# A change to a kernel

A Trainium2 kernel in raw Bass. Each change is traced through the code before it is run; then its result is given, and at the end why.

## The inputs

From the reference program:

~~~python
D_MODEL = 2048
BATCH = 1
SEQ = 256
DEPTH = 1
DEC_BATCH = 8
DEC_SEQ = 1
PAST_LEN = 2048
PAGE_SIZE = 128
A_HEADS = 12
A_HD = 64
A_W = A_HEADS * A_HD
BRANCHES = ((128, 1), (512, 4), (2048, 16))
MAX_WIN = max(w for w, _ in BRANCHES)
A_SCALE = A_HD ** -0.5
NUM_BUCKETS = 32
MAX_DISTANCE = MAX_WIN
POOL_WINDOWS = (2, 4, 8, 16)
POOL_G = len(POOL_WINDOWS)
POOL_W = D_MODEL - A_W
POOL_C = POOL_W // POOL_G
POOL_HIST = max(POOL_WINDOWS) - 1
IN_W = 3 * A_W + POOL_W
N_MEM = 256
X_HEADS = 4
X_HD = 128
X_W = X_HEADS * X_HD
X_SCALE = X_HD ** -0.5
N_GROUPS = 4
E_PER_GROUP = 8
N_EXPERTS = N_GROUPS * E_PER_GROUP
TOP_K = 2
D_EXPERT = 512
MOE_BLOCK = 128
EPS = 1e-6
kernel_name = "hymba_dilated_pool_hmoe_step"
~~~

The reference program's inputs, by name, type and shape:

~~~text
x_prompt: float32 [1, 256, 2048]
x_sample: float32 [8, 1, 2048]
cache_win_k: float32 [1, 8, 2048, 12, 64]
cache_win_v: float32 [1, 8, 2048, 12, 64]
state_pool: float32 [1, 8, 15, 1280]
cache_mem_k: float32 [1, 8, 256, 4, 128]
cache_mem_v: float32 [1, 8, 256, 4, 128]
mem_prompt: float32 [1, 256, 2048]
rel_bias: float32 [32, 12]
norm_mix_g: float32 [1, 2048]
w_in: float32 [1, 2048, 3584]
q_norm_g: float32 [1, 64]
k_norm_g: float32 [1, 64]
pool_w: float32 [1, 4, 320, 320]
pool_scale: float32 [1, 1280]
w_out: float32 [1, 2048, 2048]
norm_cross_g: float32 [1, 2048]
norm_mem_g: float32 [1, 2048]
w_cq: float32 [1, 2048, 512]
w_ck: float32 [1, 2048, 512]
w_cv: float32 [1, 2048, 512]
cq_norm_g: float32 [1, 128]
ck_norm_g: float32 [1, 128]
w_co: float32 [1, 512, 2048]
norm_ffn_g: float32 [1, 2048]
w_rg: float32 [1, 2048, 4]
b_rg: float32 [1, 4]
w_re: float32 [1, 2048, 32]
b_re: float32 [1, 32]
w_e_gate: float32 [1, 32, 2048, 512]
w_e_up: float32 [1, 32, 2048, 512]
w_e_down: float32 [1, 32, 512, 2048]
~~~

## The kernel

This version passes the check below. Parts that the changes do not touch are left out, as marked.

~~~python
from contextlib import ExitStack
import math
import numpy as np
import concourse.bass as bass
from concourse import mybir
F32 = mybir.dt.float32
I32 = mybir.dt.int32
U32 = mybir.dt.uint32
ALU = mybir.AluOpType
ACT = mybir.ActivationFunctionType
AX = mybir.AxisListType
P = 128
D = 2048
KT = D // P
SEQ = 256
PT = SEQ // P
NB = 8
TOK = SEQ + NB
H, HD = 12, 64
AW = H * HD
POOL_WINDOWS = (2, 4, 8, 16)
PG, PC = 4, 320
# ... lines 23 to 26 left out
WB = 2048
NM = 256
# ... lines 29 to 31 left out
NE = NG * EG
# ... lines 33 to 35 left out
BLK = 32
# ... lines 37 to 42 stand in the diff
    exact = NBUCKET // 2
    ratio = np.log(np.maximum(n, 1) / exact) / np.log(MAXD / exact)
# ... lines 45 to 50 left out
        mult = sum(1 for w, s in BRANCHES if 0 <= d <= w and d % s == 0)
# ... lines 52 to 61 left out
VG = 3
VC = AW // VG
# ... lines 64 to 67 left out
UC = PAD + SEQ
# ... lines 69 to 75 stand in the diff
for _k, _w in CONST_W.items():
# ... lines 77 to 79 left out
def constants():
    c = np.zeros((P, CONST_N), np.float32)
    def part(name):
# ... lines 83 to 89 stand in the diff
    m[:, NE:2 * NE] = BLK * np.arange(NE)
# ... lines 91 to 99 left out
    for g in range(VG):
        for b in range(NB):
            for hh in range(4):
                part("hmask")[32 * g + 4 * b + hh, HD * hh:HD * hh + HD] = 1.0
                part("sel")[32 * g + 4 * b + hh, NB * g + b] = 1.0
# ... lines 105 to 114 stand in the diff
           + ["kT"] * KT + ["qsum"] * 3 + ["xturn", "qsum", "xval"] + ["xturn"] * 2 + ["xval", "xsturn", "xturn", "xval", "xsvals",
# ... lines 116 to 118 left out
def hybrid_decoder_layer(nc, a):
    with ExitStack() as ctx:
        def sem(name):
# ... lines 122 to 128 stand in the diff
        hreg = sb("hreg", [P, KT * TOK])
        Z = sb("Z", [P, 12576])
        qkm = sb("qkm", [P, 4096])
        ident = sb("ident", [P, P])
        tri = sb("tri", [P, P])
        ones = sb("ones", [P, P])
        s_in = sb("s_in", [P, 3, 2, P])
        psm = sb("psm", [P, 2, NDEC])
        moec = sb("moec", [P, 2 * NE + 3 + OVB + BLK])
        poolsc = sb("poolsc", [P, PG, NB])
        corr = sb("corr", [P, NCORR])
        sel = sb("sel", [P, VG * NB])
        gT = sb("gT", [P, NGAIN])
        gE = sb("gE", [P, KT])
        gqk = sb("gqk", [P, 2, HD])
        gck = sb("gck", [P, 1, XD])
        st = sb("st", [P, 160])
# ... lines 146 to 153 left out
        slot2 = ring[:, 2, :]
        xraw = Z[:, 0:3 * D].rearrange("p (t n) -> p t n", t=3)
# ... lines 156 to 158 left out
        hmT = slot2[:, 0:KT * NM].rearrange("p (k t) -> p k t", k=KT)
# ... lines 160 to 169 stand in the diff
        sq = qkm[:, 1536:1536 + 2 * AW]
        mkT = qkm[:, H * SEQ:].rearrange("p (h m) -> p h m", h=XH)
        mv = Z[:, 9728:10752].rearrange("p (t n) -> p t n", t=2)
        mk = Z[:, 10752:11776].rearrange("p (t n) -> p t n", t=2)
# ... lines 174 to 193 left out
        hmask = qkm[:, 0:VC]
        masked = s_in[:].rearrange("p a b c -> p (a b c)")[:, 0:VC]
        CK, CV, IN0 = 0, 1, 2
        POOLW = IN0 + NCH
        WOUT = POOLW + 1
        CQ, CO = WOUT + 4, WOUT + 5
# ... lines 200 to 230 left out
        xn = Z[:, 3 * D:6 * D].rearrange("p (t n) -> p t n", t=3)
        LT = wr[:].rearrange("p k n -> p (k n)")[0:36, 0:TOK]
# ... lines 233 to 239 stand in the diff
        eq = rt[:, 512:704].rearrange("p (s t j) -> p s t j", s=2, t=3)
# ... lines 241 to 244 left out
        over_cols = rt2[0:NE, 480:480 + NE]
        down1 = [r.rearrange("p (k n) -> p k n", k=2) for r in (qkm[:, :], hreg[:, 0:4096])]
        pb = [ctx.enter_context(nc.psum_tensor(f"pb{i}", [P, 512], F32)) for i in range(8)]
# ... lines 248 to 250 left out
        ck_landed = [sem(f"ck_landed{i}") for i in range(4)]
# ... lines 252 to 257 stand in the diff
        squared, mean_ready, root_ready = sem("squared"), sem("mean_ready"), sem("root_ready")
# ... lines 259 to 261 left out
        brow_stored, bias_landed = sem("brow_stored"), sem("bias_landed")
# ... lines 263 to 275 left out
        wq_scaled = sem("wq_scaled")
# ... lines 277 to 282 left out
        xn_ready, over_done = sem("xn_ready"), sem("over_done")
        wr_scaled = sem("wr_scaled")
        router_landed = sem("router_landed")
# ... lines 286 to 300 stand in the diff
        quarter_landed = sem("quarter_landed")
        LAST_LANDED = [16, 16, 16, 16 * (NE - 1)]
        cdr = a["const"]
        def cc(name, p=P):
            lo, hi = CONST_AT[name]
            return cdr[0:p, lo:hi]
# ... lines 307 to 323 stand in the diff
                eng.wait_ge(a_filled, a_at("u", 4 * (i - IN0 - 4) + 1))
            elif i == POOLW:
                eng.wait_ge(a_filled, a_at("map", UT - 1))
            elif i < CQ:
                eng.wait_ge(v_filled, v_at("out", 4 * (i - WOUT) + 3))
            elif i == CQ:
                eng.wait_ge(v_filled, v_at("cq", 3))
# ... lines 331 to 338 left out
        def _(sp):
            def big(i):
                if i >= 2:
                    piece_used(sp, i - 2)
                dst = wk(i)
                if IN0 <= i < POOLW:
                    n = i - IN0
                    src = a["w_in"][0][:, 512 * n:512 * n + 512].rearrange("(k p) n -> p k n", p=P)
                elif i == POOLW:
                    dst, src = pw, a["pool_w"][0].rearrange("g c d -> (g c) d").rearrange("(k p) d -> p k d", p=P)
                elif WOUT <= i < CQ:
                    n = i - WOUT
                    src = a["w_out"][0][:, 512 * n:512 * n + 512].rearrange("(k p) n -> p k n", p=P)
                else:
                    src = a[{CV: "w_cv", CQ: "w_cq", CO: "w_co"}[i]][0]
# ... lines 354 to 360 stand in the diff
            for j in range(4):
                sp.dma_start(wk(CK)[:, 4 * j:4 * j + 4], wck[:, 4 * j:4 * j + 4]).then_inc(ck_landed[j], 16)
            for t in range(2):
                sp.dma_start(xraw[:, t], a["x_prompt"][0, P * t:P * t + P]).then_inc(x_landed[t], 16)
            sp.dma_start(xraw[0:NB, 2], a["x_sample"][:, 0]).then_inc(x_landed[2], 16)
            big(CV)
            for w, lo, n in (("w_rg", 0, NG), ("w_re", NG, NE)):
# ... lines 368 to 380 stand in the diff
            sp.dma_start(a["mem_v_prompt"][0, 0].rearrange("(t p) h e -> p t (h e)", p=P), mv).then_inc(mem_stored, 16)
# ... lines 382 to 409 left out
            def gate_up(i, e, half):
                for m in range(2):
                    w = a[("w_e_gate", "w_e_up")[m]][0]
                    src = w[e] if isinstance(i, int) else w[bass.ds(e, 1)].rearrange("o k n -> (o k) n")
                    sp.dma_start(ring[:, half, 4096 * m:4096 * m + 4096].rearrange("p (k n) -> p k n", k=8),
                                 src.rearrange("(p k) n -> p k n", k=KT)[:, 8 * half:8 * half + 8, :])\
                        .then_inc(gu_landed[half], 16)
            def gate_up_quarter(e, half, q, landed):
                k, at = 8 * half + 4 * q, 2048 * q
                for m in range(2):
                    src = a[("w_e_gate", "w_e_up")[m]][0][e].rearrange("(p k) n -> p k n", k=KT)
                    sp.dma_start(ring[:, half, 4096 * m + at:4096 * m + at + 2048].rearrange("p (k n) -> p k n", k=4),
# ... lines 422 to 428 stand in the diff
                    sp.wait_ge(gu_used[half], i)
# ... lines 430 to 436 stand in the diff
            down(0, 0)
            sp.wait_ge(a_filled, a_at("xval", 3))
            sp.dma_start(down1[0], w1[:, 0:2]).then_inc(dn1_landed, 16)
            piece_used(sp, CO)
            gate_up(0, 0, 1)
            sp.dma_start(down1[1], w1[:, 2:4]).then_inc(dn1_landed, 16)
            for half in range(2):
                for q in range(2):
                    sp.wait_ge(*((gu_used[half], 1) if q else (first_quarter, half + 1)))
# ... lines 446 to 450 left out
            sp.wait_ge(gu_used[1], NE - 1)
# ... lines 452 to 458 stand in the diff
            sp.wait_ge(slots_ready, 1)
            n_over = sp.value_load(ov_i[0:1, OVB:OVB + 1], min_val=0, max_val=OVB)
# ... lines 461 to 475 left out
        def _(pool):
# ... lines 477 to 482 left out
            def key_rows(b):
# ... lines 484 to 487 left out
                pool.dma_start(qrep[:, b % 2], qs_dram[b:b + 1, :].to_broadcast([P, AW])).then_inc(key_landed[b % 2], 16)
# ... lines 489 to 492 left out
            def memory_rows(kv, b, buf, landed):
# ... lines 494 to 500 stand in the diff
            for i in range(4):
                pool.dma_start(rbs[0:NBUCKET, i, 0:H], a["rel_bias"]).then_inc(const_landed, 16)
            for i, g in enumerate(("q_norm_g", "k_norm_g")):
                pool.dma_start(gqk[:, i, :], a[g].to_broadcast([P, HD])).then_inc(const_landed, 16)
# ... lines 505 to 510 stand in the diff
            key_rows(0)
# ... lines 512 to 514 left out
            pool.wait_ge(a_freed, a_at("sin", 4))
# ... lines 516 to 538 left out
        def _(pe):
# ... lines 540 to 542 left out
            def vbank(name):
                nonlocal nv
                if nv >= 4:
                    pe.wait_ge(v_freed, nv - 3)
                assert nv >= len(V_ORDER) or V_ORDER[nv] == name, (nv, name, V_ORDER[nv])
                nv += 1
                return VB[(nv - 1) % 4]
            def abank(name):
                nonlocal na
                if na >= 4:
                    pe.wait_ge(a_freed, na - 3)
                assert A_ORDER[na] == name, (na, name, A_ORDER[na])
                na += 1
                return AB[(na - 1) % 4]
# ... lines 557 to 559 left out
            def project(xt, w, tile, bk, filled, n=512):
                for k in range(KT):
                    last = mm(bk[:, 0:n], xt[:, k, tile * P:tile * P + P], w[:, k, 0:n], start=(k == 0), stop=(k == KT - 1))
                last.then_inc(filled, 1)
# ... lines 564 to 580 left out
            def memory_keys(tile, bk, filled):
                for k in range(KT):
                    if k % 4 == 0:
                        pe.wait_ge(ck_landed[k // 4], 16)
                    if k % 2 == 0:
                        pe.wait_ge(v_freed, v_at("mem", k // 2))
                    last = mm(bk[:, :], hmT[:, k, tile * P:tile * P + P], wk(CK)[:, k, :], start=(k == 0), stop=(k == KT - 1))
# ... lines 588 to 600 stand in the diff
            mm(bk[0:H, 0:384], rb[0:33], ohp[0:33, :], start=True, stop=True).then_inc(v_filled, 1)
            bk = vbank("bias")
            mm(bk[:, 0:NDEC], rbs[0:33].rearrange("p i h -> p (i h)"), ohs[0:33, :], start=True, stop=True)\
                .then_inc(v_filled, 1)
            pe.wait_ge(diag_ready, 1)
            bk = vbank("scale")
            for t in range(3):
# ... lines 608 to 615 stand in the diff
                bk = abank("mk")
# ... lines 617 to 620 left out
                last.then_inc(a_filled, 1)
            pe.wait_ge(h_ready, KT)
            for n in range(5):
                width = 512 if n < 4 else 256
                piece_landed(pe, IN0 + n)
# ... lines 626 to 636 stand in the diff
                    piece_landed(pe, IN0 + 4 + c // 4)
                w = wk(IN0 + 4 + c // 4)[:, :, P * (c % 4):P * (c % 4) + P]
# ... lines 639 to 641 left out
                last.then_inc(a_filled, 1)
# ... lines 643 to 765 left out
            for b in range(1, NB):
                for _ in range(2 if b in (3, 4, 6) else 1):
                    pool_map(kt)
# ... lines 769 to 779 stand in the diff
                w = wk(WOUT + o // 4)[:, :, P * (o % 4):P * (o % 4) + P]
                bk = vbank("out")
# ... lines 782 to 787 stand in the diff
                last.then_inc(v_filled, 1)
# ... lines 789 to 791 left out
                bk = abank("kT")
# ... lines 793 to 802 stand in the diff
                if KT - 1 in ks:
                    last.then_inc(v_filled, 1)
# ... lines 805 to 928 left out
            mm(bk[:, 0:96], tri[:], pairs, start=False, stop=True).then_inc(v_filled, 1)
            keep_busy(9)
            all_emptied()
            pe.wait_ge(xn_ready, 12)
            pe.wait_ge(back_copied, 12)
# ... lines 934 to 951 stand in the diff
                    n = P if t < 2 else NB
                    last = nc.tensor.transpose(pb[2][:, P * t:P * t + n], gw[0:n, t].rearrange("p c j -> p (c j)"), ident[0:n, 0:n])
                last.then_inc(gt_filled, 1)
# ... lines 955 to 982 left out
            def expert(i, last_of_all=False):
                first = isinstance(i, int) and i == 0
# ... lines 985 to 988 left out
                for half in range(2):
                    in_two = second or last_of_all and half == 1
                    whole = (gu_landed[half], 32 * (i + 1))
                    pe.wait_ge(*((second_landed[half], 32) if second else (quarter_landed, 32) if in_two else whole))
                    w = ring[:, half, :].rearrange("p (m k n) -> p m k n", m=2, k=8)
                    for k8 in range(8):
                        if in_two and k8 == 4:
# ... lines 996 to 1025 stand in the diff
                    w = [down1[f // 2][:, f % 2] for f in range(4)]
                else:
                    pe.wait_ge(dn_landed, 16 * i)
                for f in range(4):
                    for c in range(4):
                        last = mm(pb[3][32 * c:32 * c + 32, :], aT[:, 32 * f:32 * f + 32], w[f][:, 512 * c:512 * c + 512],
# ... lines 1032 to 1041 stand in the diff
                expert(i)
# ... lines 1043 to 1072 left out
        def _(act):
            na = nroot = nsq = 0
            copy = nc.scalar.copy
            def filled(name):
                nonlocal na
                assert A_ORDER[na] == name, (na, name, A_ORDER[na])
                na += 1
                act.wait_ge(a_filled, na)
                return AB[(na - 1) % 4]
            def freed(ins):
                ins.then_inc(a_freed, 1)
            parts = 0
            def cache_part(n=1):
                nonlocal parts
                for _ in range(n):
                    b, kv, q = parts // 8, parts // 4 % 2, parts % 4
                    parts += 1
                    src = a[("cache_win_k", "cache_win_v")[kv]][0, b, 1:WB].rearrange("s h e -> s (h e)")
                    dst = a[("win_k_sample", "win_v_sample")[kv]][0, b, 0:WB - 1].rearrange("s h e -> s (h e)")
                    if q == 3:
                        act.dma_start(dst[2032:WB - 1], src[2032:WB - 1]).then_inc(copied, 16)
                    r = slice(512 * q, 512 * q + 512 if q < 3 else 2032)
                    act.dma_start(dst[r].rearrange("(j e) n -> e j n", e=16), src[r].rearrange("(j e) n -> e j n", e=16))\
                        .then_inc(copied, 16)
# ... lines 1097 to 1119 left out
            for t in range(3):
                n = P if t < 2 else NB
                act.wait_ge(x_landed[t], 16)
# ... lines 1123 to 1126 left out
            freed(nc.scalar.mul(mk[:, 0, :], filled("ck")[:, :], st[:, 21:22]))
# ... lines 1128 to 1134 stand in the diff
            for t in range(2):
# ... lines 1136 to 1142 stand in the diff
            cache_part(2)
            for n in range(5):
                width = 512 if n < 4 else 256
                if n == 3:
                    act.wait_ge(a_freed, na)
                    act.wait_ge(v_freed, v_at("in", 2))
                    for done, t in enumerate((2, 0, 1)):
                        if done:
# ... lines 1151 to 1162 stand in the diff
                    cache_part(2 if j == 7 else 1)
# ... lines 1164 to 1178 left out
            def turned(p):
                for i in range(2):
                    freed(copy(prT(i), filled("turn")[:, 0:384]))
            def value(p):
                freed(copy(mix(p)[:, 0:SEQ], filled("val")[:, 0:SEQ]))
            channels(0)
            for s in range(2):
                for pair in range(0, PAIRS, 2):
                    freed(copy(qkT[:, s, pair:pair + 2, :].rearrange("p j t -> p (j t)"), filled("qk")[:, :]))
            channels(1)
# ... lines 1189 to 1301 left out
            def rows_back(j):
# ... lines 1303 to 1310 stand in the diff
                        copy(x3s[32 * j:32 * j + NB, :], pb[5 + t][32 * j:32 * j + NB, :]).then_inc(back_copied, 1)
# ... lines 1312 to 1319 left out
            copy(LT, pb[4][0:36, 0:TOK]).then_inc(logits_copied, 1)
# ... lines 1321 to 1323 left out
            act.wait_ge(exp_in, 1)
# ... lines 1325 to 1348 stand in the diff
            with act.If(n_over > 0):
# ... lines 1350 to 1361 left out
        def _(dve):
# ... lines 1363 to 1365 left out
            def filled(name=None):
                nonlocal nv
                assert name is None or V_ORDER[nv] == name, (nv, name, V_ORDER[nv])
                nv += 1
                dve.wait_ge(v_filled, nv)
                return VB[(nv - 1) % 4]
            def freed(ins):
                ins.then_inc(v_freed, 1)
# ... lines 1374 to 1428 left out
            for t in range(3):
                last = V.tensor_scalar(dg[:, t, :], ident[:], st[:, 9 + t:10 + t], None, ALU.mult)
# ... lines 1431 to 1437 stand in the diff
            dve.wait_ge(v_freed, nv)
            dve.wait_ge(a_freed, a_at("x", KT - 1))
            scaled_rows(0)
# ... lines 1441 to 1449 stand in the diff
            def project(n, width=512):
                freed(V.tensor_copy(z[:, 1, 512 * n:512 * n + width], filled("in")[:, 0:width]))
            def sample_scores(b):
                key_ready(dve, b)
                rows = kbuf[b % 2]
# ... lines 1455 to 1465 stand in the diff
                head_norm(z, t, P if t < 2 else NB, 2 * H, HD, sq, gqk, qk_normed)
# ... lines 1467 to 1493 left out
            def pool_sums(tiles, levels, only_last=None):
                j0, n = tiles[0], len(tiles)
                link(TT(S0[:, 0:n, 1:UC], uT[:, j0:j0 + n, 1:UC], uT[:, j0:j0 + n, 0:UC - 1], ALU.add))
                for lv in range(1, levels):
                    src, dst = (S0, S1) if lv % 2 else (S1, S0)
# ... lines 1499 to 1502 left out
            def pool_mean(g, r, n, j, i, tiles):
# ... lines 1504 to 1506 left out
                link(TT(s[:, :, 0:w - 1], s[:, :, 0:w - 1], corr[r:r + n, lo:lo + w - 1].unsqueeze(1).to_broadcast([n, tiles, w - 1]), ALU.mult))
# ... lines 1508 to 1513 stand in the diff
                sample_scores(p + 3)
                normalise(p)
                if p == 4:
                    dve.wait_ge(a_freed, a_at("u", 2))
                    dve.wait_ge(a_filled, a_at("uout", 0))
# ... lines 1519 to 1571 left out
            for o in range(KT):
                freed(TT(xT[:, o, :], filled("out")[:, 0:TOK], xT[:, o, :], ALU.add))
                if o == 2:
                    dve.wait_ge(a_filled, a_at("sel"))
                    V.memset(q_flat, 0.0)
# ... lines 1577 to 1587 stand in the diff
                bk = VB[(v_at("cq", h) - 1) % 4]
                dve.wait_ge(a_freed, a_at("qsum", h))
# ... lines 1590 to 1736 left out
            def blocks_over():
# ... lines 1738 to 1741 left out
                link(V.tensor_reduce(cm2[0:NE, 0, :], c2[0:NE, 0, :], AX.X, ALU.add))
# ... lines 1743 to 1749 stand in the diff
                link(TT(cmp, cmp, moec[:, NE:2 * NE], ALU.subtract))
# ... lines 1751 to 1764 left out
            def choose(i):
# ... lines 1766 to 1772 left out
                if not (isinstance(i, int) and i == 0):
                    V.tensor_tensor(pick, eq[:, 0], eq[:, 1], ALU.add).then_inc(picked, 1)
                    dve.wait_ge(picked, i + 1)
                    V.tensor_tensor(pick, pick, st[:, 9:12].unsqueeze(2).to_broadcast([P, 3, BLK]), ALU.mult).then_inc(pick_ready, 1)
                V.tensor_scalar(slots[:], slots[:], -float(BLK), None, ALU.add).then_inc(slots_moved, 1)
            def weigh(i):
                V.tensor_tensor(eqg, eq, gates[:].unsqueeze(3).to_broadcast([P, 2, 3, BLK]), ALU.mult).then_inc(eqg_ready, 1)
                dve.wait_ge(eqg_ready, i + 1)
# ... lines 1781 to 1789 stand in the diff
                if t == 2:
# ... lines 1791 to 1794 left out
                last.then_inc(y_added, 1)
# ... lines 1796 to 1804 left out
            def expert(i, last_of_all=False):
                first = isinstance(i, int) and i == 0
# ... lines 1807 to 1817 left out
# ... lines 1818 to 1832 stand in the diff
                expert(i)
# ... lines 1834 to 1863 left out
~~~

## The check

Each version is built for the chip and then run in the instruction-level simulator with its race detector on. The run must end, and the outputs must be finite and agree with the reference within bounds. A version can fail by a data race, a semaphore race, a deadlock, NaN or inf, wrong values, a read of memory that it has not written, or a refusal by the build. The simulator fills memory that was never written with NaN and refuses most reads of bytes that still belong to an earlier tile.

## Change 1, to the kernel above

~~~diff
--- before.py
+++ after.py
@@ -37,6 +37,7 @@
 OVB = 2 * TOK // BLK
 NBLK = NE + OVB
 NBUCKET, MAXD = 32, 2048
+REPS = 32
 BRANCHES = ((128, 1), (512, 4), (2048, 16))
 def bucket(dist):
     n = np.asarray(dist, dtype=np.int64)
@@ -69,7 +70,7 @@
 NGAIN = 4 * KT + UT + 1
 CORR = [(g, sum(w - 1 for w in POOL_WINDOWS[:g]), w - 1) for g, w in enumerate(POOL_WINDOWS)]
 NCORR = sum(n for _, _, n in CORR)
-CONST_W = dict(ident=P, tri=P, moe=NE + NE + 3 + OVB + BLK, corr=NCORR, pools=PG * NB, flip=P, hmask=VC, sel=VG * NB,
+CONST_W = dict(ident=P, tri=P, moe=NE + NE + 3 + OVB + BLK, corr=NCORR, pools=PG * NB, hmask=VC, sel=VG * NB,
                ohp=384, ohs=NDEC)
 CONST_AT = {}
 _at = 0
@@ -83,7 +84,6 @@
         a, b = CONST_AT[name]
         return c[:, a:b]
     part("ident")[:] = np.eye(P)
-    part("flip")[:] = np.eye(P)[::-1]
     part("tri")[:] = np.triu(np.ones((P, P)), 1)
     m = part("moe")
     m[:, NE - NG:NE] = NG - np.arange(NG)
@@ -105,10 +105,10 @@
     part("ohp")[0:NBUCKET + 1] = bias_columns([255 - v for v in range(384)])
     part("ohs")[0:NBUCKET + 1] = bias_columns(DEC_DIST)
     return c
-V_ORDER = (["mem"] * 8 + ["gains"] + ["ck"] + ["bias"] * 2 + ["scale"] + ["cv", "in", "in"] + ["flip"] * 6 + ["in"] * 3
+V_ORDER = (["mem"] * 8 + ["gains"] + ["ck"] + ["bias"] * 2 + ["scale"] + ["cv"] * 2 + ["in"] * 5
            + ["score"] * 12 + ["sscore"] * 2 + ["state", "svals"] + ["out"] * KT + ["cq"] * 3 + ["xscore"] * 2 + ["cq"] + ["xscore"] * 2
            + ["xsscore", "ssum", "logits", "pos"])
-A_ORDER = (["ck"] + ["x"] * 16 + ["cv"] + ["mk"] * 2 + ["in", "sin"] * 5
+A_ORDER = (["ck"] + ["x"] * 16 + ["mk"] * 2 + ["in", "sin"] * 5
            + ["u"] + ["qk"] * 6 + ["u", "u"] + ["turn"] * 2 + ["u", "uout", "val"] + ["turn"] * 2
            + ["u", "val"] + ["turn"] * 2 + ["u", "uout", "val"] + ["turn"] * 2 + ["u", "val"] + ["turn"] * 2
            + ["u", "val"] + ["turn"] * 2 + ["u", "uout", "val"] + ["sturn"] * 2 + ["u", "uout"] + ["map"] * UT + ["sel"]
@@ -122,7 +122,7 @@
             return ctx.enter_context(nc.semaphore(name))
         def sb(name, shape, dt=F32):
             return ctx.enter_context(nc.sbuf_tensor(name, shape, dt))
-        bias_dram = nc.dram_tensor("bias_rows", (H, 384), F32, kind="Internal").ap()
+        bias_dram = nc.dram_tensor("bias_rows", (H, REPS, 384), F32, kind="Internal").ap()
         qs_dram = nc.dram_tensor("sample_queries", (NB, AW), F32, kind="Internal").ap()
         ring = sb("ring", [P, 3, 8192])
         xT = sb("xT", [P, KT, TOK])
@@ -160,10 +160,7 @@
         rb = psm[:, 0, 0:H]
         rbs = psm[:, 0, 16:144].rearrange("p (i h) -> p i h", i=4)
         bias = slot2[:, 4608:4608 + H * SEQ].rearrange("p (h j) -> p h j", h=H)
-        bias_flat = slot2[:, 4608:4608 + H * SEQ]
         biasS = slot2[:, 7680:7680 + NDEC]
-        flip = slot2[:, 8192 - P:8192]
-        hankel = qkm[:, 0:H * SEQ]
         ohp = qkm[:, 0:384]
         ohs = qkm[:, 384:384 + NDEC]
         brow = qkm[:, 768:768 + 384]
@@ -233,7 +230,7 @@
         xfree = xT[:].rearrange("p k t -> p (k t)")
         rt = xfree[:, 0:1600]
         xe = xfree[:, 1600:2112]
-        XT = xfree[:, 2112:2624].rearrange("p (j s) -> p j s", j=4)
+        XT = xfree[:, 2112:2624].rearrange("p (k s) -> p k s", k=KT)
         ge, gd, gr, hid, aT = (xfree[:, 2624 + 128 * i:2752 + 128 * i] for i in range(5))
         GT = xfree[:, 3264:3264 + TOK]
         yo = rt[:, 0:512]
@@ -252,6 +249,7 @@
         x_landed = [sem(f"x_landed{i}") for i in range(3)]
         mem_landed = [sem("mem_landed0"), sem("mem_landed1")]
         w_landed = [sem("w_landed0"), sem("w_landed1")]
+        cq_landed = [sem(f"cq_landed{i}") for i in range(4)]
         v_filled, v_freed = sem("v_filled"), sem("v_freed")
         a_filled, a_freed = sem("a_filled"), sem("a_freed")
         dve_seq = sem("dve_seq")
@@ -286,15 +284,15 @@
         exp_in, exp_out = sem("exp_in"), sem("exp_out")
         pairs_ready, over_cols_ready, over_filled = sem("pairs_ready"), sem("over_cols_ready"), sem("over_filled")
         slots_ready = sem("slots_ready")
-        pick_ready, xe_filled, xe_ready = sem("pick_ready"), sem("xe_filled"), sem("xe_ready")
+        pick_ready, xe_filled, xe_turned = sem("pick_ready"), sem("xe_filled"), sem("xe_turned")
         eq_ready, picked, slots_moved, eqg_ready = sem("eq_ready"), sem("picked"), sem("slots_moved"), sem("eqg_ready")
         gw_ready, gt_filled, gt_ready = sem("gw_ready"), sem("gt_filled"), sem("gt_ready")
         gu_landed, gu_used = [sem("gu_landed0"), sem("gu_landed1")], [sem("gu_used0"), sem("gu_used1")]
         first_quarter, second_landed = sem("first_quarter"), [sem("second_landed0"), sem("second_landed1")]
         dn_landed, dn1_landed, dn_used = sem("dn_landed"), sem("dn1_landed"), sem("dn_used")
-        xt_filled, xt_ready = sem("xt_filled"), sem("xt_ready")
+        xt_ready = sem("xt_ready")
         gate_exp, hid_seq, hid_ready = sem("gate_exp"), sem("hid_seq"), sem("hid_ready")
-        hidT_filled, hidT_ready = sem("hidT_filled"), sem("hidT_ready")
+        hidT_ready = sem("hidT_ready")
         yo_ready, y_filled, y_added = sem("yo_ready"), sem("y_filled"), sem("y_added")
         x_final, out_filled = sem("x_final"), sem("out_filled")
         last_landed = [sem(f"last_landed{i}") for i in range(3)] + [dn_landed]
@@ -307,17 +305,17 @@
         def wk(i):
             return ring[:, i % 2, :].rearrange("p (k n) -> p k n", k=KT)
         def piece_landed(eng, i):
-            assert i != CK
+            assert i not in (CK, CQ)
             eng.wait_ge(w_landed[i % 2], 16 * (i // 2 + i % 2))
         def v_at(name, j=0):
             return nth(V_ORDER, name, j)
         def a_at(name, j=0):
             return nth(A_ORDER, name, j)
-        N_FIRST, N_CONST = 6, 18
+        N_FIRST, N_CONST = 6, 17
         SQ_OUT, SQ_CQ, SQ_CO = 10, 10 + KT, 14 + KT
         def piece_used(eng, i):
             if i in (CK, CV):
-                eng.wait_ge(v_filled, v_at(("ck", "cv")[i]))
+                eng.wait_ge(v_filled, v_at("ck") if i == CK else v_at("cv", 1))
             elif i < IN0 + 4:
                 eng.wait_ge(v_filled, v_at("in", i - IN0))
             elif i < POOLW:
@@ -354,7 +352,11 @@
                     src = src.rearrange("(p k) n -> p k n", k=KT) if i == CV else src.rearrange("(k p) n -> p k n", p=P)
                     if i == CO:
                         dst = ring[:, i % 2, :].rearrange("p (k n) -> p k n", k=XH)
-                sp.dma_start(dst, src).then_inc(w_landed[i % 2], 16)
+                if i == CQ:
+                    for j in range(4):
+                        sp.dma_start(dst[:, 4 * j:4 * j + 4], src[:, 4 * j:4 * j + 4]).then_inc(cq_landed[j], 16)
+                else:
+                    sp.dma_start(dst, src).then_inc(w_landed[i % 2], 16)
             for t in range(2):
                 sp.dma_start(memr[:, t], a["mem_prompt"][0, P * t:P * t + P]).then_inc(mem_landed[t], 16)
             wck = a["w_ck"][0].rearrange("(p k) n -> p k n", k=KT)
@@ -368,13 +370,6 @@
                 sp.dma_start(wr[:, :, lo:lo + n], a[w][0].rearrange("(k p) n -> p k n", p=P)).then_inc(router_landed, 16)
             sp.dma_start(b36[:, NG:36], a["b_re"].to_broadcast([P, NE])).then_inc(router_landed, 16)
             big(IN0)
-            sp.wait_ge(v_freed, v_at("bias", 0))
-            sp.dma_start(bias_dram[:, :], brow[0:H, :]).then_inc(brow_stored, 16)
-            sp.wait_ge(brow_stored, 16)
-            sp.wait_ge(v_freed, v_at("bias", 1))
-            sp.dma_start(hankel.rearrange("p (h j) -> p h j", h=H),
-                         bass.AP(tensor=bias_dram.tensor, offset=0, ap=[[1, P], [384, H], [1, SEQ]]))\
-                .then_inc(bias_landed, 16)
             big(IN0 + 1)
             sp.wait_ge(mk_normed, 3)
             sp.dma_start(a["mem_k_prompt"][0, 0].rearrange("(t p) h e -> p t (h e)", p=P), mk).then_inc(mem_stored, 16)
@@ -422,7 +417,7 @@
                                  src[:, k:k + 4, :]).then_inc(landed, 16)
             def down(i, e):
                 src = a["w_e_down"][0][e] if isinstance(i, int) else a["w_e_down"][0][bass.ds(e, 1)].rearrange("o k n -> (o k) n")
-                sp.dma_start(slot2.rearrange("p (k n) -> p k n", k=4), src.rearrange("(k p) n -> p k n", p=P))\
+                sp.dma_start(slot2, src.rearrange("(p k) n -> p (k n)", k=4))\
                     .then_inc(dn_landed, 16)
             def expert_weights(i, e):
                 for half in range(2):
@@ -430,7 +425,7 @@
                     gate_up(i, e, half)
                 sp.wait_ge(dn_used, i)
                 down(i, e)
-            w1 = a["w_e_down"][0][1].rearrange("(k p) n -> p k n", p=P)
+            w1 = a["w_e_down"][0][1].rearrange("(p k) n -> p k n", k=4)
             piece_used(sp, CQ)
             gate_up(0, 0, 0)
             sp.wait_ge(v_filled, v_at("xsscore"))
@@ -452,7 +447,7 @@
             for q in range(2):
                 gate_up_quarter(NE - 1, 1, q, gu_landed[1] if q else quarter_landed)
             sp.wait_ge(dn_used, NE - 1)
-            w = a["w_e_down"][0][NE - 1].rearrange("(k p) n -> p k n", p=P)
+            w = a["w_e_down"][0][NE - 1].rearrange("(p k) n -> p k n", k=4)
             for q in range(4):
                 c, f = slice(1024 * (q // 2), 1024 * (q // 2) + 1024), slice(2 * (q % 2), 2 * (q % 2) + 2)
                 sp.dma_start(slot2.rearrange("p (k n) -> p k n", k=4)[:, f, c], w[:, f, c]).then_inc(last_landed[q], 16)
@@ -494,7 +489,7 @@
                 c = a[("cache_mem_k", "cache_mem_v")[kv]][0, b].rearrange("(t p) h e -> p t (h e)", p=P)
                 pool.dma_start(buf, c).then_inc(landed, 16)
             for dst, src in ((rb[0:NBUCKET], a["rel_bias"]), (ohp[0:33], cc("ohp", 33)), (ohs[0:33], cc("ohs", 33)),
-                             (tri[:], cc("tri")), (flip, cc("flip")), (moec[:], cc("moe")), (corr[:], cc("corr")),
+                             (tri[:], cc("tri")), (moec[:], cc("moe")), (corr[:], cc("corr")),
                              (poolsc[:].rearrange("p g b -> p (g b)"), cc("pools")), (sel[:], cc("sel"))):
                 pool.dma_start(dst, src).then_inc(const_landed, 16)
             pool.wait_ge(zeros_ready, 1)
@@ -505,6 +500,13 @@
             pool.dma_start(gck[:, 0, :], a["ck_norm_g"].to_broadcast([P, XD])).then_inc(const_landed, 16)
             pool.dma_start(b36[:, 0:NG], a["b_rg"].to_broadcast([P, NG])).then_inc(const_landed, 16)
             pool.dma_start(gE[:], a["norm_ffn_g"][0].rearrange("(p k) -> p k", k=KT)).then_inc(const_landed, 16)
+            pool.wait_ge(v_freed, v_at("bias", 0))
+            pool.dma_start(bias_dram[:, :, :], brow[0:H, :].unsqueeze(1).to_broadcast([H, REPS, 384])).then_inc(brow_stored, 16)
+            pool.wait_ge(brow_stored, 16)
+            for r in range(0, P, REPS):
+                pool.dma_start(bias[r:r + REPS],
+                               bass.AP(tensor=bias_dram.tensor, offset=P - 1 - r, ap=[[384 - 1, REPS], [384 * REPS, H], [1, SEQ]]))\
+                    .then_inc(bias_landed, 16)
             pool.wait_ge(pads_ready, 1)
             pool.wait_ge(mem_stored, 2 * 16)
             pool.wait_ge(sample_stored, 2 * 16)
@@ -588,13 +590,6 @@
                 last.then_inc(filled, 1)
             memory_keys(0, abank("ck"), a_filled)
             memory_keys(1, vbank("ck"), v_filled)
-            for t in range(3):
-                pe.wait_ge(x_landed[t], 16)
-            for k in range(KT):
-                bk = abank("x")
-                for t in range(2):
-                    turn(bk[:, P * t:P * t + P], xraw[:, t, P * k:P * k + P], ident[:])
-                turn(bk[:, SEQ:TOK], xraw[0:NB, 2, P * k:P * k + P], ident[0:NB, 0:NB]).then_inc(a_filled, 1)
             pe.wait_ge(const_landed, 16 * N_CONST)
             pe.wait_ge(zeros_ready, 2)
             bk = vbank("bias")
@@ -608,8 +603,18 @@
                 n = P if t < 2 else NB
                 last = mm(bk[:, P * t:P * t + n], ones[0:n, :], dg[0:n, t, 0:n], start=True, stop=True)
             last.then_inc(v_filled, 1)
+            for t in range(3):
+                pe.wait_ge(x_landed[t], 16)
             piece_landed(pe, CV)
-            project(hmT, wk(CV), 0, abank("cv"), a_filled)
+            cv0 = vbank("cv")
+            for k in range(KT):
+                last = mm(cv0[:, :], hmT[:, k, 0:P], wk(CV)[:, k, :], start=(k == 0), stop=(k == KT - 1))
+                if k == KT - 1:
+                    last.then_inc(v_filled, 1)
+                bk = abank("x")
+                for t in range(2):
+                    turn(bk[:, P * t:P * t + P], xraw[:, t, P * k:P * k + P], ident[:])
+                turn(bk[:, SEQ:TOK], xraw[0:NB, 2, P * k:P * k + P], ident[0:NB, 0:NB]).then_inc(a_filled, 1)
             project(hmT, wk(CV), 1, vbank("cv"), v_filled)
             pe.wait_ge(mk_normed, 2)
             for pair in range(2):
@@ -626,11 +631,6 @@
                 project(hT, wk(IN0 + n), 0, abank("in"), a_filled, width)
                 project_sample(wk(IN0 + n), abank("sin"), width // 4)
                 project(hT, wk(IN0 + n), 1, vbank("in"), v_filled, width)
-                if n == 1:
-                    pe.wait_ge(bias_landed, 16)
-                    for f in range(6):
-                        mm(vbank("flip")[:, :], flip, hankel[:, 512 * f:512 * f + 512], start=True, stop=True)\
-                            .then_inc(v_filled, 1)
             def channels(j):
                 c = 2 + j
                 if c % 4 == 0:
@@ -769,11 +769,12 @@
                     kt += 1
                 sample_values(b)
             assert kt == UT
-            pe.wait_ge(v_freed, v_at("svals"))
-            bk = abank("sel")
-            for i in range(2):
-                last = mm(bk[:, 24 * i:24 * i + 24], masked[0:96, P * i:P * i + P], sel[0:96, :], start=True, stop=True)
-            last.then_inc(a_filled, 1)
+            def choose_heads():
+                pe.wait_ge(v_freed, v_at("svals"))
+                bk = abank("sel")
+                for i in range(2):
+                    last = mm(bk[:, 24 * i:24 * i + 24], masked[0:96, P * i:P * i + P], sel[0:96, :], start=True, stop=True)
+                last.then_inc(a_filled, 1)
             for o in range(KT):
                 if o % 4 == 0:
                     piece_landed(pe, WOUT + o // 4)
@@ -782,6 +783,8 @@
                 for i, k in enumerate([*range(PAIRS, KT), *range(PAIRS)]):
                     if o == 0 and k == PAIRS:
                         pe.wait_ge(a_freed, a_at("map", UT - 1))
+                    if o == 0 and k == KT - 1:
+                        choose_heads()
                     if o == 0 and k == 0:
                         pe.wait_ge(a_freed, a_at("sel"))
                     last = mm(bk[:, 0:TOK], w[:, k, :], mix(k), start=(i == 0), stop=(i == KT - 1))
@@ -793,10 +796,11 @@
                 for h in range(XH):
                     last = turn(bk[:, P * h:P * h + P], xk[b % 2][:, t, XD * h:XD * h + XD], ident[:])
                 last.then_inc(a_filled, 1)
-            pe.wait_ge(wq_scaled, 4)
             def cross_query(h, bk=None, ks=range(KT)):
                 bk = bk or vbank("cq")
                 for k in ks:
+                    if h == 0 and k % 4 == 0:
+                        pe.wait_ge(wq_scaled, k // 4 + 1)
                     if h == 0 and k == KT - 1:
                         pe.wait_ge(v_freed, v_at("out", KT - 1))
                     last = mm(bk[:, 0:TOK], wk(CQ)[:, k, XD * h:XD * h + XD], xT[:, k, :], start=(k == 0), stop=(k == KT - 1))
@@ -934,18 +938,15 @@
             def gather(i):
                 pe.wait_ge(pick_ready, i + 1)
                 if not (isinstance(i, int) and i == 0):
-                    pe.wait_ge(xt_ready, i)
+                    pe.wait_ge(xe_turned, i)
                 for t in range(3):
                     n = P if t < 2 else NB
+                    if t == 1 and not (isinstance(i, int) and i < 2):
+                        pe.wait_ge(y_added, 3 * i - 4)
                     for c in range(4):
                         last = mm(pb[0][32 * c:32 * c + 32, :], pick[0:n, t, :], xn[0:n, t, 512 * c:512 * c + 512],
                                   start=(t == 0), stop=(t == 2))
                 last.then_inc(xe_filled, 1)
-            def turn_rows(i):
-                pe.wait_ge(xe_ready, i + 1)
-                for j in range(4):
-                    last = nc.tensor.transpose(pb[0][:, P * j:P * j + P], xe[:, P * j:P * j + P], ident[:])
-                last.then_inc(xt_filled, 1)
             def turn_gates(i):
                 pe.wait_ge(gw_ready, i + 1)
                 for t in range(3):
@@ -996,30 +997,31 @@
                             pe.wait_ge(*whole)
                         k = 8 * half + k8
                         for c in range(4):
-                            last = mm(pb[1][32 * c:32 * c + 32, 0:256], XT[:, k % 4, 32 * (k // 4):32 * (k // 4) + 32],
+                            last = mm(pb[1][32 * c:32 * c + 32, 0:256], XT[:, k, :],
                                       w[:, :, k8, P * c:P * c + P], start=(k == 0), stop=(k == KT - 1))
                         if first and k8 == 3:
                             last.then_inc(first_quarter, 1)
                     last.then_inc(gu_used[half], 1)
+                    if first and half == 0:
+                        pe.wait_ge(over_cols_ready, 1)
+                        mm(pb[3][:, 0:NE], ones[0:NE, :], over_cols, start=True, stop=True).then_inc(over_filled, 1)
                     if not first:
                         combine_in_turn(i, half)
                 if last_of_all:
                     combine(i, 2, pb[0:1])
-                pe.wait_ge(hid_ready, i + 1)
-                nc.tensor.transpose(pb[2][:, 0:P], hid, ident[:]).then_inc(hidT_filled, 1)
                 if not last_of_all:
                     gather(i + 1)
                     if not first:
-                        pe.wait_ge(y_added, 3 * i - 1)
-                    turn_rows(i + 1)
-                    if not first:
                         combine_in_turn(i, 2)
+                if not first:
+                    pe.wait_ge(gt_ready, i)
+                turn_gates(i)
                 pe.wait_ge(hidT_ready, i + 1)
-                turn_gates(i)
                 if last_of_all:
                     return
                 w = [slot2[:, D * f:D * f + D] for f in range(4)]
                 if first:
+                    pe.wait_ge(over_done, 1)
                     pe.wait_ge(dn_landed, 16)
                 elif isinstance(i, int) and i == 1:
                     pe.wait_ge(dn1_landed, 2 * 16)
@@ -1032,10 +1034,6 @@
                                   start=(f == 0), stop=(f == 3))
                 last.then_inc(dn_used, 1)
             gather(0)
-            turn_rows(0)
-            pe.wait_ge(over_cols_ready, 1)
-            mm(pb[1][:, 0:NE], ones[0:NE, :], over_cols, start=True, stop=True).then_inc(over_filled, 1)
-            pe.wait_ge(over_done, 1)
             expert(0)
             expert(1)
             with pe.Fori(2, NE - 1) as i:
@@ -1128,7 +1126,7 @@
             cache_part(2)
             for k in range(KT):
                 freed(copy(xT[:, k, :], filled("x")[:, 0:TOK]))
-                if k % 8 == 7:
+                if k % 4 == 3:
                     cache_part()
             act.wait_ge(a_freed, a_at("ck"))
             act.wait_ge(v_freed, v_at("ck"))
@@ -1136,7 +1134,6 @@
                 if t:
                     act.wait_ge(mk_normed, t)
                 head_squares(mk, t, P, XW, msq, XH)
-            freed(nc.scalar.mul(mv[:, 0, :], filled("cv")[:, :], st[:, 21:22]))
             cache_part(2)
             for pair in range(2):
                 freed(copy(mkT[:, 2 * pair:2 * pair + 2, :].rearrange("p j t -> p (j t)"), filled("mk")[:, :]))
@@ -1151,12 +1148,12 @@
                             act.wait_ge(qk_normed, done)
                         head_squares(z, t, P if t < 2 else NB, 2 * AW, sq, 2 * H)
                 freed(copy(z[:, 0, 512 * n:512 * n + width], filled("in")[:, 0:width]))
-                cache_part((2, 2, 2, 1, 0)[n])
+                cache_part((2, 1, 2, 1, 0)[n])
                 bk, w = filled("sin"), width // 4
                 for c in range(4):
                     last = copy(z[0:NB, 2, 512 * n + w * c:512 * n + w * c + w], bk[32 * c:32 * c + NB, 0:w])
                 freed(last)
-                cache_part((2, 3, 2, 1, 1)[n])
+                cache_part((2, 2, 2, 1, 1)[n])
             def channels(j):
                 freed(copy(uT[:, j, PAD:UW], filled("u")[:, 0:TOK]))
                 if j:
@@ -1303,8 +1300,7 @@
                 for t in range(3):
                     n = P if t < 2 else NB
                     act.wait_ge(back_filled, 3 * j + t + 1)
-                    copy(xn[0:n, t, :].rearrange("p (k m) -> p k m", k=KT)[:, :, 32 * j:32 * j + 32],
-                         pb[5 + t][0:n, :].rearrange("p (m k) -> p k m", k=KT)).then_inc(xn_ready, 1)
+                    copy(xn[0:n, t, 512 * j:512 * j + 512], pb[5 + t][0:n, :]).then_inc(xn_ready, 1)
                     if t < 2:
                         copy(x3[:, t, 512 * j:512 * j + 512], pb[5 + t][:, :]).then_inc(back_copied, 1)
                     else:
@@ -1325,24 +1321,16 @@
             nc.scalar.activation(rt[:, 1380:1392], rt[:, 1380:1392], ACT.Exp).then_inc(exp_out, 1)
             act.wait_ge(exp_in, 2)
             nc.scalar.activation(rt[:, 1392:1395], rt[:, 1392:1395], ACT.Exp).then_inc(exp_out, 1)
-            def rows_out(i):
-                act.wait_ge(xe_filled, i + 1)
-                nc.scalar.copy(xe, pb[0][:, :]).then_inc(xe_ready, 1)
             def block_out(i):
                 act.wait_ge(dn_used, i + 1)
                 nc.scalar.copy(yo, pb[3][:, :]).then_inc(yo_ready, 1)
             def expert(i, last_of_all=False):
                 act.wait_ge(gu_used[1], i + 1)
                 nc.scalar.activation(ge, pb[1][:, 0:P], ACT.Exp, scale=-1.0).then_inc(gate_exp, 1)
-                act.wait_ge(hidT_filled, i + 1)
-                nc.scalar.copy(aT, pb[2][:, 0:P]).then_inc(hidT_ready, 1)
-                if not last_of_all:
-                    rows_out(i + 1)
                 act.wait_ge(gt_filled, i + 1)
                 nc.scalar.copy(GT, pb[2][:, 0:TOK]).then_inc(gt_ready, 1)
                 if not last_of_all:
                     block_out(i)
-            rows_out(0)
             with act.Fori(0, NE - 1) as i:
                 expert(i)
             n_over = act.value_load(ov_i[0:1, OVB:OVB + 1], min_val=0, max_val=OVB)
@@ -1431,7 +1419,7 @@
             last.then_inc(diag_ready, 1)
             freed(V.tensor_scalar(mk[:, 1, :], filled("ck")[:, :], st[:, 22:23], None, ALU.mult))
             dve.wait_ge(const_landed, 16 * N_CONST)
-            freed(V.tensor_copy(brow[0:H, :], filled("bias")[0:H, 0:384]))
+            freed(V.tensor_scalar(brow[0:H, :], filled("bias")[0:H, 0:384], -1.0, None, ALU.mult))
             freed(V.tensor_scalar(biasS, filled("bias")[:, 0:NDEC], -1.0, None, ALU.mult))
             V.tensor_scalar(gqk[:, 0, :], gqk[:, 0, :], -HD ** -0.5, None, ALU.mult)
             freed(V.tensor_copy(rbc[:], filled("scale")[:, 0:TOK]))
@@ -1441,9 +1429,9 @@
             V.memset(uT[:, :, 0:PAD], 0.0)
             for t in range(2):
                 head_norm(mk, t, P, XH, XD, msq, gck, mk_normed)
-            freed(V.tensor_scalar(mv[:, 1, :], filled("cv")[:, :], st[:, 22:23], None, ALU.mult))
+            for t in range(2):
+                freed(V.tensor_scalar(mv[:, t, :], filled("cv")[:, :], st[:, 21 + t:22 + t], None, ALU.mult))
             dve.wait_ge(v_freed, nv)
-            dve.wait_ge(a_freed, a_at("cv"))
             dve.nop().then_inc(mk_normed, 1)
             V.memset(kbuf[0][96:P, 1:3], 0.0)
             V.memset(kbuf[1][96:P, 1:3], 0.0).then_inc(pads_ready, 1)
@@ -1455,11 +1443,8 @@
                 link(TT(rows, rows, qrep[:, b % 2].unsqueeze(1).to_broadcast([P, 3, AW]), ALU.mult))
                 V.tensor_reduce(s_in[:, :, b // 4, 32 * (b % 4):32 * (b % 4) + H], rows.rearrange("p t (h e) -> p t h e", e=HD),
                                 AX.X, ALU.add).then_inc(keys_used, 1)
-            for n in range(2):
+            for n in range(3):
                 project(n)
-            for f in range(6):
-                freed(V.tensor_scalar(bias_flat[:, 512 * f:512 * f + 512], filled("flip")[:, :], -1.0, None, ALU.mult))
-            project(2)
             dve.wait_ge(v_freed, nv)
             dve.wait_ge(a_freed, a_at("sin", 2))
             for t in (2, 0, 1):
@@ -1508,6 +1493,7 @@
                 u = uT[r:r + n, j:j + tiles, PAD:UC]
                 link(V.scalar_tensor_tensor(out=u, in0=s, scalar=1.0 / w, in1=u, op0=ALU.mult, op1=ALU.subtract))
             dve.wait_ge(keys_stored, 16)
+            dve.wait_ge(bias_landed, 16 * (P // REPS))
             dve.wait_ge(a_freed, a_at("qk", 5))
             for p in range(5):
                 enter(p)
@@ -1577,11 +1563,11 @@
                     V.memset(s_flat, 0.0).then_inc(own_zero, 1)
                 if o:
                     add_squares(o - 1, SQ_OUT, 0)
-                if o in (KT - 3, KT - 2):
-                    piece_landed(dve, CQ)
-                    for k in range(8 * (o - KT + 3), 8 * (o - KT + 3) + 8, 4):
-                        w = wk(CQ)[:, k:k + 4, :]
-                        TT(w, w, gT[:, 2 * KT + k:2 * KT + k + 4].unsqueeze(2).to_broadcast([P, 4, 512]), ALU.mult).then_inc(wq_scaled, 1)
+                if o >= KT - 4:
+                    k = 4 * (o - KT + 4)
+                    dve.wait_ge(cq_landed[o - KT + 4], 16)
+                    w = wk(CQ)[:, k:k + 4, :]
+                    TT(w, w, gT[:, 2 * KT + k:2 * KT + k + 4].unsqueeze(2).to_broadcast([P, 4, 512]), ALU.mult).then_inc(wq_scaled, 1)
             add_squares(KT - 1, SQ_OUT, 0)
             def query_norm(h):
                 dve.wait_ge(v_filled, v_at("cq", h))
@@ -1743,7 +1729,7 @@
                 V.tensor_scalar(over_cols, tri[0:NE, 0:NE], cm2[0:NE, 0, :], None, ALU.mult).then_inc(over_cols_ready, 1)
             def slots_over():
                 dve.wait_ge(over_filled, 1)
-                xb = pb[1]
+                xb = pb[3]
                 link(V.tensor_scalar(cmp, xb[:, 0:NE], float(BLK), float(NE * BLK - BLK) - FAR, ALU.mult, ALU.add))
                 link(TT(xinc, xb[:, 0:NE], xo, ALU.add))
                 dve.nop().then_inc(over_done, 1)
@@ -1781,9 +1767,11 @@
                 V.tensor_tensor(gw, eqg[:, 0].unsqueeze(2).to_broadcast([P, 3, 4, BLK]),
                                 eqg[:, 1].unsqueeze(2).to_broadcast([P, 3, 4, BLK]), ALU.add).then_inc(gw_ready, 1)
             def rows_in(i):
-                dve.wait_ge(xt_filled, i + 1)
-                V.tensor_tensor(XT.rearrange("p j (c s) -> p j c s", c=4), pb[0][:, :].rearrange("p (j c s) -> p j c s", j=4, c=4),
-                                gE[:].rearrange("p (c j) -> p j c", j=4).unsqueeze(3).to_broadcast([P, 4, 4, 32]),
+                dve.wait_ge(xe_filled, i + 1)
+                V.transpose(xe.rearrange("p (k s) -> p k s", k=KT), pb[0][:, :].rearrange("p (q k) -> p k q", k=KT))\
+                    .then_inc(xe_turned, 1)
+                dve.wait_ge(xe_turned, i + 1)
+                V.tensor_tensor(XT, xe.rearrange("p (k s) -> p k s", k=KT), gE[:].unsqueeze(2).to_broadcast([P, KT, BLK]),
                                 ALU.mult).then_inc(xt_ready, 1)
             def add_results(blocks, t, banks=pb[4:8]):
                 dve.wait_ge(y_filled, 3 * (blocks - 1) + t + 1)
@@ -1818,15 +1806,17 @@
                 V.tensor_tensor(gd, pb[1][:, 0:P], gr, ALU.mult).then_inc(hid_seq, 1)
                 dve.wait_ge(hid_seq, 3 * i + 3)
                 V.tensor_tensor(hid, pb[1][:, P:2 * P], gd, ALU.mult).then_inc(hid_ready, 1)
+                dve.wait_ge(hid_ready, i + 1)
+                V.transpose(aT.rearrange("p (f s) -> p f s", f=4), hid.rearrange("p (q f) -> p f q", f=4)).then_inc(hidT_ready, 1)
                 if not first:
                     add_results(i, 1)
                     add_results(i, 2, pb[0:1] if last_of_all else pb[4:8])
                 if not last_of_all:
                     rows_in(i + 1)
             choose(0)
+            rows_in(0)
             weights_of_pairs()
             blocks_over()
-            rows_in(0)
             slots_over()
             expert(0)
             with dve.Fori(1, NE - 1) as i:
~~~

### Trace

1. Hunks in order.
- `REPS = 32` is added; `flip` leaves `CONST_W` and `constants()`.
- V_ORDER loses six "flip" and gains one "cv"; A_ORDER loses "cv".
- `bias_dram` becomes (12, 32, 384); `bias_flat`, `flip` and `hankel` go.
- `XT` becomes [P,16,32]; `cq_landed[0..3]` and `xe_turned` are new; `xe_ready`, `xt_filled` and `hidT_filled` go.
- N_CONST 18→17; `piece_used(CV)` moves to "cv",1; CQ loads in four DMAs.
- SP loses the bias block; down weights become `(p k)`; the pool queue gains the bias DMAs.
- PE: "x" turns interleave with cv0, flips go, "sel" moves into out 0, `cross_query` waits per quarter, gather and expert waits change, over matmul moves to pb[3].
- ACT: cache parts move, `xn` is stored plain, `rows_out` and the aT copy go.
- DVE: `brow` is negated, both mv tiles are scaled, bias wait, CQ scaling over four trips, two block transposes, `rows_in(0)` moves earlier.

2. Constants. Printed const DMAs: list of 8, rbs 4, gqk 2, gck, b36, gE, which is 17. `N_CONST = 17` agrees. The pool queue then waits `v_freed` for bias 0, which DVE frees after `const_landed` 17·16; all 17 were issued earlier, so there is no cycle.

3. Bias values. The AP for chunk r has offset 127−r and steps 383, 12288, 1. Row q reads 384q + (127−r−q+j), so bias[p,h,j] = row[127−p+j]. Before, hankel gave row[p+j] and the flip turned p into 127−p: the same value. The range is 0..382, inside a replica. The sign moved into `brow`. The store waits `brow_stored` 16 before the reads; DVE waits `bias_landed` 64 = 16·4.

4. Does anything overwrite `brow` (qkm 768:1152) while its DMA reads? `sq` starts at 1536 and `mkT` at 3072, so neither meets it. `qkT` is defined in left-out lines; if it sits at qkm 0:3072, ACT's "qk" copies need an order after `brow_stored`. Only the pool queue waits it, and the printed DVE wait on `bias_landed` precedes `enter(p)`, not the qk copies. The waits of PE before "qk" are left out. This stays open; the copies come after five projections. Likewise the earlier users of slot2 4608:7680 are not printed.

5. V bank order: mem 8, gains, ck, bias 2, scale = 13. cv0 waits `v_freed` 10 (ck), cv1 waits 11. DVE frees ck and the biases before it waits for "x" 15. ACT's x copies need only PE's turns. PE now waits `diag_ready` before the turns; the diag rests on squares of xraw, which ACT makes before `filled("ck")`. No circular wait appears.

6. mv: `st[:, 21 + t:22 + t]` gives 21 and 22, as the former pair. The nop on `mk_normed` follows `v_freed` nv, so SP's stores see both. CV's slot is released at cv1, the later of its two fills.

7. CQ. NCH = 7, hence POOLW 9, WOUT 10, CQ 14, CO 15. CQ was the last `w_landed[0]` piece, so the count of no later piece shifts; CO uses index 1. DVE trip o=12 waits `cq_landed[0]` and scales k 0..3; o=15 scales 12..15. SP can load CQ once out 11 is filled, before DVE needs it. Can PE read xT[k] too early? `wq_scaled` 1 follows DVE's add for o=12; 2, 3 and 4 follow 13, 14, 15. PE at k=8..11 needs only xT to 11, and k=12 waits for 4. Closed.

8. "sel": in out 0 the order is 6..15, 0..5. `choose_heads` runs at k=15, after map UT−1 is waited and before k=0 waits for sel. A_ORDER keeps map, sel. Its `bk` is local, so out's bank survives.

9. Expert layout. xn column d; gather puts d=512c+16q+k at partition 32c+s. The view is [P,16,32], and a block transpose within each 32 rows yields xe[32c+q, k, s], so the weight row is 16·(32c+q)+k. That equals `(p k)` and gE's `(p k)`. For hid: column 4q+f at 32c+s becomes aT[32c+q, f, s], unit 4·(32c+q)+f, matching `(p k)` with k=4 in down, w1 and the last weights.

10. Legality: the Trainium skill's VectorE page gives the DVE transpose 32×32 blocks to SBUF, both outputs are SBUF. Both operands are fp32, with one PSUM input, readable at element alignment by the PSUM page. Whether the builder takes three-dimensional views is not stated.

11. pb[0]: gather(i) waits `xe_turned` i, which rows_in(i−1) raises after its read. gather(i+1) at t=1 waits `y_added` 3(i+1)−4 = 3i−1, the old value; for i=1 that is 2. DVE reaches add_results(i,1) after hid, whose inputs PE has already produced. XT is rewritten after gate_exp i+1, which follows gu_used[1], so PE's reads are over. The same chain protects aT: down(i−1) precedes gate/up(i) on PE, and matmuls complete in order.

12. pb[2]: hid no longer visits it; turn_gates(i) writes after `gt_ready` i, waited for i≥1. GT is rewritten only after gt_filled i+1, issued behind combine (i,2). gw of i is made before the printed DVE tail. pb[1] is rewritten at i+1 only after `hidT_ready` i+1.

13. pb[3]: "pos" is now V index 63, VB[3], possibly this bank; `all_emptied()` precedes the experts. The over matmul waits `over_cols_ready`, and down(0) waits `over_done` after DVE's reads. DVE's rows_in(0) needs only gather(0), so blocks_over follows. ACT may now write ge (2624:2752) during slots_over; rt2's place is left out.

14. Cache parts: x loop 2→4, "in" −1, "sin" −1, so the total holds.

15. Weighing: no printed line gives a failure. The riskiest access is the pool queue's read of `brow` against a later qkm write, whose order rests partly on unseen lines; next is the strided block transpose from pb[0], closed on data by `xe_filled` and `xe_turned`. The expectation is a pass, with a data race as the main alternative.

Verdict before the run: it passes the check (chance of passing: 66 in 100).

### Result

The version failed with a data race.

~~~text
RaceCondition: Single-core race (core 0)
WRITE(qkm) without proper synchronization with prior op READ(qkm) that updates brow_stored to 16, but this WRITE only waited on brow_stored >= 0. The prior op is SDMA packets on SWDGE queue 0 (qPoolDynamic) engines 0,1,2,3,4,5,6,7,8,9,10,11 (#17 on engine 0).
Prior Instruction I-263 :  PL DMACopy wait:S[v_freed]>=11 out=[dt.float32@bias_rows_set:[[384, 384], [1, 1], [1, 384]]] in=[dt.float32@qkm_set+768:[[4096, 12], [0, 32], [1, 384]]] queue=qPoolDynamic mode=Copy oob_is_err=True cce_op=AluOpType.bypass single_packet=False ant_dge_precooked=False  update:S[brow_stored]+=16
Current Instruction I-3337 : ACT TensorCopy wait:S[a_filled]>=32 out=[dt.float32@qkm_set+512:[[4096, 128], [1, 512]]] in=[dt.float32@pb7_set:[[512, 128], [1, 512]]]  update:S[a_freed]++1
~~~

## Trying a fix

Step 4 found it: the pool queue's read of `brow`, qkm 768:1152, against ACT's copy at `a_filled` 32, the second "qk", writing qkm 512:1024. ACT never waits `brow_stored`. Its wait belongs before the "qk" loop, covering the third copy, at 1024, as well.

~~~diff
--- before.py
+++ after.py
@@ -1180,4 +1180,5 @@
                 freed(copy(mix(p)[:, 0:SEQ], filled("val")[:, 0:SEQ]))
             channels(0)
+            act.wait_ge(brow_stored, 16)
             for s in range(2):
                 for pair in range(0, PAIRS, 2):
~~~

The store alone raises `brow_stored`, so 16 means that its read of `brow` is complete before any "qk" copy writes. The pool queue issues it after bias 0 is freed, long before "qk", so no cycle or count changes. The remaining risk lies in the expert phase, which the stopped run never reached: the block transposes from pb[0], and ACT writing `ge` while `slots_over` may still use scratch whose place is left out. Chance of passing: 72 in 100.

The patched version passed the check.

The pass confirms that the order missing between the store's read of `brow` and ACT's "qk" copies was the fault, and the risk forecast for the expert phase did not show; the patched version was not run on a chip. The wait cures it. It also holds the first "qk" copy, which fills columns 0 to 511 and misses `brow`, so it orders one copy more than the fault needs. The same wait before the second copy would be enough, as the later copies follow it in ACT's program order.

## Why change 1 failed

A compute engine's later write over a buffer that a DMA reads must be ordered after that DMA's completion, for example by a wait on it, direct or passed on. Before the change SP loaded `hankel` after the store, and `pe.wait_ge(bias_landed, 16)` stood ahead of PE's "qk" fills; it left with the flips. The Trainium skill's DMA page names the full count as the ordering available, so on a chip a late store could send query values as bias.

The trace in hindsight. Step 4 reached the exact pair and left it open: "This stays open; the copies come after five projections." Five projections are elapsed time, not an order, and step 15 still forecast a pass with part of the order resting on "unseen lines".

The definition of `qkT` is left out, but its place could be inferred. The copies span 2 × 6 × 256 = 3072 columns, and `mkT = qkm[:, H * SEQ:]` starts at 3072, so `qkm` 0 to 3071 was the likely place.

No step listed the waits that left with the flips. The removed `pe.wait_ge(bias_landed, 16)` was the order that PE passed on to ACT through `a_filled`.

The counts rechecked in steps 5, 7, 13 and 14 hold.

To carry over. When a DMA moves to another queue, or a wait that followed it is deleted, list every later engine write to the DMA's source buffer and find the wait on the DMA's completion, direct or passed on, that now precedes it. Distance in the program does not stand in for that wait.
